# A change to a kernel

A Trainium2 kernel in Tile for eight cores. Each change is traced through the code before it is run; then its result is given, and at the end why.

## The inputs

From the reference program:

~~~python
D_MODEL = 2048
BATCH = 1
SEQ = 256
DEPTH = 1
SSM_EXPAND = 2
D_INNER = SSM_EXPAND * D_MODEL
SSM_HEAD_DIM = 64
SSM_HEADS = D_INNER // SSM_HEAD_DIM
SSM_GROUPS = 8
SSM_HEADS_PER_GROUP = SSM_HEADS // SSM_GROUPS
SSM_STATE = 128
SSM_CONV = 4
SSM_CHUNK = 256
D_XBC = D_INNER + 2 * SSM_GROUPS * SSM_STATE
ATTN_HEAD_DIM = 128
ATTN_HEADS = D_MODEL // ATTN_HEAD_DIM
D_ATTN = ATTN_HEADS * ATTN_HEAD_DIM
MOBA_BLOCK = 256
MOBA_TOPK = 3
MOBA_QCHUNK = 32
REL_BUCKETS = 32
REL_MAX_DIST = 128
D_FF = 5632
FFN_CONV = 3
EPS = 1e-6
IN_SPLITS = (D_INNER, D_XBC, SSM_HEADS, D_ATTN, D_ATTN, D_ATTN, 2 * D_MODEL)
D_IN_PROJ = sum(IN_SPLITS)
kernel_name = "hybrid_ssd_moba_convffn"
_drawn_inputs = setup_float32
def setup_float32(seed: int = 0) -> dict:
    key = jax.random.key(0)
    ks = jax.random.split(key, 24)
    f32 = jnp.float32
    def nrm(k, shape, scale):
        return jax.random.normal(k, shape, f32) * scale
    dt0 = jnp.exp(jax.random.uniform(ks[5], (DEPTH, SSM_HEADS), f32, math.log(1e-3), math.log(1e-1)))
    return {
        "x": nrm(ks[0], (BATCH, SEQ, D_MODEL), 1.0),
        "attn_norm_w": 1.0 + nrm(ks[1], (DEPTH, D_MODEL), 0.02),
        "w_in": nrm(ks[2], (DEPTH, D_MODEL, D_IN_PROJ), D_MODEL ** -0.5),
        "b_gate": nrm(ks[3], (DEPTH, 2 * D_MODEL), 0.02),
        "ssm_conv_w": nrm(ks[4], (DEPTH, SSM_CONV, D_XBC), SSM_CONV ** -0.5),
        "ssm_conv_b": nrm(ks[6], (DEPTH, D_XBC), 0.02),
        "ssm_dt_bias": dt0 + jnp.log(-jnp.expm1(-dt0)),
        "ssm_a_log": jnp.log(jax.random.uniform(ks[7], (DEPTH, SSM_HEADS), f32, 1.0, 16.0)),
        "ssm_d": 1.0 + nrm(ks[8], (DEPTH, SSM_HEADS), 0.1),
        "ssm_norm_w": 1.0 + nrm(ks[9], (DEPTH, D_INNER), 0.02),
        "q_norm_w": 1.0 + nrm(ks[10], (DEPTH, ATTN_HEAD_DIM), 0.02),
        "k_norm_w": 1.0 + nrm(ks[11], (DEPTH, ATTN_HEAD_DIM), 0.02),
        "rel_bias": nrm(ks[12], (REL_BUCKETS, ATTN_HEADS), 0.5),
        "w_ssm_out": nrm(ks[13], (DEPTH, D_INNER, D_MODEL), D_INNER ** -0.5),
        "w_attn_out": nrm(ks[14], (DEPTH, D_ATTN, D_MODEL), D_ATTN ** -0.5),
        "w_out": nrm(ks[15], (DEPTH, D_MODEL, D_MODEL), D_MODEL ** -0.5),
        "ffn_norm_w": 1.0 + nrm(ks[16], (DEPTH, D_MODEL), 0.02),
        "w_up": nrm(ks[17], (DEPTH, D_MODEL, 2 * D_FF), D_MODEL ** -0.5),
        "ffn_conv_w": nrm(ks[18], (DEPTH, FFN_CONV, 2 * D_FF), FFN_CONV ** -0.5),
        "ffn_conv_b": nrm(ks[19], (DEPTH, 2 * D_FF), 0.02),
        "w_down": nrm(ks[20], (DEPTH, D_FF, D_MODEL), D_FF ** -0.5),
    }
def setup_float32(seed=0):
    import zlib
    import numpy as np
    out = dict(_drawn_inputs(seed))
    spreads = {}
    factors = {'attn_norm_w': 3.18,
     'b_gate': 8.0,
     'ssm_conv_b': 3.889,
     'ssm_norm_w': 5.463,
     'q_norm_w': 8.0,
     'k_norm_w': 8.0,
     'ffn_norm_w': 4.356,
     'ffn_conv_b': 4.303,
     'ssm_d': 42.442}
    for name, (base, spread) in spreads.items():
        noise = np.random.default_rng([zlib.crc32(name.encode()), seed]).standard_normal(out[name].shape)
        drawn = base * np.exp(spread * noise) if base else spread * noise
        out[name] = __import__('jax').numpy.asarray(drawn.astype(out[name].dtype))
    for name, factor in factors.items():
        out[name] = (out[name] * factor).astype(out[name].dtype)
    return out
def setup_inputs():
    return {k: jnp.asarray(v).astype(jnp.bfloat16) for k, v in setup_float32(0).items()}
~~~

## The kernel

This version passes the check below. Parts that the changes do not touch are left out, as marked.

~~~python
import math
import ml_dtypes
import numpy as np
import concourse.bass as bass
from concourse import mybir
AX = ("core_a", "core_b", "hbm")
F32 = mybir.dt.float32
BF = mybir.dt.bfloat16
ACT = mybir.ActivationFunctionType
ALU = mybir.AluOpType
D = 2048
S = 256
KT = 16
NEG = -1e30
EPS = 1e-6
OFF_Z, OFF_X = 0, 4096
OFF_B, OFF_C = 8192, 9216
OFF_DT = 10240
OFF_Q = 10304
OFF_K, OFF_V = OFF_Q + 2048, OFF_Q + 4096
OFF_G = OFF_Q + 6144
GROUPS = [list(range(8))]
# ... lines 23 to 35 left out
def _bucket(dist):
    n = np.maximum(dist, 0)
    nf = np.maximum(n, 1).astype(np.float32)
    large = 16 + (np.log(nf / np.float32(16)) / np.float32(math.log(8)) * np.float32(16)).astype(np.int32)
    large = np.minimum(large, 31)
    return np.where(n < 16, n, large)
# ... lines 42 to 58 left out
def kernel(tc, ins, outs):
    nc = tc.nc
    V, A, P, T, SY = nc.vector, nc.scalar, nc.gpsimd, nc.tensor, nc.sync
    out = outs[0]
    c_bf, c_big = _consts()
    d_bf = nc.inline_tensor(c_bf, name="c_bf")
    d_big = nc.inline_tensor(c_big, name="c_big")
    ps_ = SY.partition_id()
    pp_ = P.partition_id()
    def cols(w, off, n, stride):
        return w[0][:, bass.ds(ps_ * stride + off, n)].rearrange("(k p) n -> p k n", p=128)
    from contextlib import ExitStack
    with ExitStack() as root:
        root.enter_context(tc.manual_schedule(engines={mybir.EngineType.PE, mybir.EngineType.Activation, mybir.EngineType.DVE, mybir.EngineType.Pool}))
        const = root.enter_context(tc.tile_pool(name="const", bufs=1))
        wts = root.enter_context(tc.tile_pool(name="wts", bufs=1))
        exch = root.enter_context(tc.tile_pool(name="exch", bufs=1))
        keep = root.enter_context(tc.tile_pool(name="keep", bufs=1))
        dram = root.enter_context(tc.tile_pool(name="dram", bufs=1, space=bass.MemoryType.DRAM))
        pmm = root.enter_context(tc.tile_pool(name="pmm", bufs=4, space=bass.MemoryType.PSUM))
        paux = root.enter_context(tc.tile_pool(name="paux", bufs=4, space=bass.MemoryType.PSUM))
        def mm_ps(name):
            return pmm.tile([128, 512], F32, tag="mm", name=name)
        def aux_ps(name, dt=F32):
            return paux.tile([128, 512 if dt == F32 else 1024], dt, tag="aux", name=name)
        ph1 = ExitStack()
        p1 = ph1.enter_context(tc.tile_pool(name="p1", bufs=1))
        p0 = ph1.enter_context(tc.tile_pool(name="p0", bufs=1))
        wz = p1.tile([128, 256], BF, name="wz")
        V.memset(wz[:], 0.0)
        pw = paux.tile([128, 512], F32, tag="aux", name="ps_warm")
# ... lines 90 to 92 left out
        def after(inst, dep, why):
            tc.add_manual_dep(inst.ins, dep.ins.name, mybir.DependencyInfo(mybir.DependencyClass.Sync, mybir.DependencyReason.DATA), reason=why)
        def wdma(dst, src, depth=3):
            d = SY.dma_start(out=dst, in_=src)
            if len(chain) >= depth:
                after(d, chain[-depth], "bounded weight prefetch depth")
            chain.append(d)
            return d
        cbf = const.tile([128, 512], BF, name="cbf")
        A.dma_start(out=cbf[:], in_=d_bf[:, :])
        ident, ones, maskneg = cbf[:, 0:128], cbf[:, 128:256], cbf[:, 256:384]
        x = p0.tile([128, 2, D], BF, name="x", offset=0)
        xin = ins["x"][0].rearrange("(t p) n -> p t n", p=128)
        v1 = const.tile([16, 128], BF, name="v1")
        A.dma_start(out=v1[:], in_=ins["attn_norm_w"][0].rearrange("(k p) -> k p", p=128))
        def load_x(hf):
            for t in range(2):
                SY.dma_start(out=x[:, t, hf * 1024:(hf + 1) * 1024], in_=xin[:, t, hf * 1024:(hf + 1) * 1024])
        load_x(0)
        cf = const.tile([128, 384], F32, name="cf")
        P.memset(cf[:, 256:384], 1.0)
        P.tensor_copy(cf[:, 0:128], cbf[:, 0:128])
        P.tensor_copy(cf[:, 128:256], cbf[:, 384:512])
        ident_f, triu_f, ones_f = cf[:, 0:128], cf[:, 128:256], cf[:, 256:384]
        va = const.tile([6, 5, 128], BF, name="va")
        dtb = const.tile([128, 2, 8], BF, name="dtb")
        cw = ins["ssm_conv_w"][0]
        cb_ = ins["ssm_conv_b"][0]
        vc = const.tile([8, 128], BF, name="vc")
        qkb = const.tile([128, 2, 128], BF, name="qkb")
        tab = const.tile([64, 2], BF, name="tab")
        cbig = const.tile([128, 1408], BF, name="cbig")
        P.memset(cbig[64:128, 0:1024], 0.0)
        dcol = const.tile([128, 4], BF, name="dcol")
        sel, oh = cbig[:, 0:1024], cbig[0:64, 1024:1408]
        vg = const.tile([6, 128], BF, name="vg")
        xsl = p1.tile([128, 2, 256], BF, name="xsl")
        vb = const.tile([11, 4, 128], BF, name="vb")
        bg = ins["b_gate"][0]
        fw = ins["ffn_conv_w"][0]
        fb = ins["ffn_conv_b"][0]
        P.memset(tab[:], 0.0)
        P.memset(tab[32:64, :], NEG)
        dsk = ins["ssm_d"][0].rearrange("(j q) -> q j", q=2)
        smalls_ = [
            (va[0:4, 0:4, :], cw[:, bass.ds(ps_ * 512, 512)].rearrange("k (j p) -> j k p", p=128)),
            (va[4:5, 0:4, :], cw[:, bass.ds(ps_ * 128 + 4096, 128)].rearrange("k (j p) -> j k p", p=128)),
            (va[5:6, 0:4, :], cw[:, bass.ds(ps_ * 128 + 5120, 128)].rearrange("k (j p) -> j k p", p=128)),
            (va[0:4, 4, :], cb_[bass.ds(ps_ * 512, 512)].rearrange("(j p) -> j p", p=128)),
            (va[4:5, 4, :], cb_[bass.ds(ps_ * 128 + 4096, 128)].rearrange("(j p) -> j p", p=128)),
            (va[5:6, 4, :], cb_[bass.ds(ps_ * 128 + 5120, 128)].rearrange("(j p) -> j p", p=128)),
            (dtb[:, 0, :], ins["ssm_dt_bias"][0].partition_broadcast(128)),
            (dtb[:, 1, :], ins["ssm_a_log"][0].partition_broadcast(128)),
            (cbig[0:64, :], d_big[:, :]),
            (tab[0:32, :], ins["rel_bias"][:, :]),
            (dcol[0:64, :], dsk[0].partition_broadcast(64)),
            (dcol[64:128, :], dsk[1].partition_broadcast(64)),
            (vc[0:4, :], ins["ssm_norm_w"][0].rearrange("(j p) -> j p", p=128)),
            (qkb[:, 0, :], ins["q_norm_w"][0].partition_broadcast(128)),
            (qkb[:, 1, :], ins["k_norm_w"][0].partition_broadcast(128)),
            (vg[0:2, :], bg[bass.ds(ps_ * 256, 256)].rearrange("(j p) -> j p", p=128)),
            (vg[2:4, :], bg[bass.ds(ps_ * 256 + 2048, 256)].rearrange("(j p) -> j p", p=128)),
            (vg[4:6, :], ins["ffn_norm_w"][0].rearrange("(j p) -> j p", p=128)),
            (xsl[:], ins["x"][0][:, bass.ds(ps_ * 256, 256)].rearrange("(t p) n -> p t n", p=128)),
        ]
        for gi, (base, row) in enumerate(((0, 0), (5632, 6))):
            smalls_ += [
                (vb[row:row + 5, 0:3, :], fw[:, bass.ds(ps_ * 704 + base, 640)].rearrange("k (j p) -> j k p", p=128)),
                (vb[row:row + 5, 3, :], fb[bass.ds(ps_ * 704 + base, 640)].rearrange("(j p) -> j p", p=128)),
                (vb[5:6, 0:3, 64 * gi:64 * gi + 64], fw[:, bass.ds(ps_ * 704 + base + 640, 64)].rearrange("k (j p) -> j k p", p=64)),
                (vb[5:6, 3, 64 * gi:64 * gi + 64], fb[bass.ds(ps_ * 704 + base + 640, 64)].rearrange("(j p) -> j p", p=64)),
            ]
        def sdma(n):
            with nc.allow_non_contiguous_dma(reason="few tiny vectors"):
                for _ in range(min(n, len(smalls_))):
                    d, sr = smalls_.pop(0)
                    SY.dma_start(out=d, in_=sr)
        w_in = ins["w_in"]
        def wt(off, shape, name, dt=BF):
            return wts.tile(shape, dt, name=name, offset=off)
        w_dt = const.tile([128, KT, 8], BF, name="w_dt")
        w_xs = wt(0, [128, KT, 512], "w_xs")
        w_b = wt(16384, [128, KT, 128], "w_b")
        w_c = wt(20480, [128, KT, 128], "w_c")
        w_z = wt(24576, [128, KT, 512], "w_z")
        w_q = wt(40960, [128, KT, 256], "w_q")
        w_k = wt(49152, [128, KT, 256], "w_k")
        w_v = wt(57344, [128, KT, 256], "w_v")
        w_g = wt(65536, [128, 2, KT, 256], "w_g")
        for q in range(4):
            wdma(w_xs[:, 4 * q:4 * q + 4, :], cols(w_in, OFF_X, 512, 512)[:, 4 * q:4 * q + 4, :])
            if q == 0:
                load_x(1)
            sdma(2 if q else 0)
            if q == 2:
                wdma(w_dt[:], cols(w_in, OFF_DT, 8, 8))
                sdma(2)
        for q in range(4):
            wdma(w_z[:, 4 * q:4 * q + 4, :], cols(w_in, OFF_Z, 512, 512)[:, 4 * q:4 * q + 4, :])
            sdma(1)
        wdma(w_b[:], cols(w_in, OFF_B, 128, 128))
        sdma(2)
        wdma(w_c[:], cols(w_in, OFF_C, 128, 128))
        for w_, off in ((w_q, OFF_Q), (w_k, OFF_K), (w_v, OFF_V)):
            for q in range(2):
                wdma(w_[:, 8 * q:8 * q + 8, :], cols(w_in, off, 256, 256)[:, 8 * q:8 * q + 8, :])
                sdma(2)
        for b in range(2):
            for q in range(2):
                wdma(w_g[:, b, 8 * q:8 * q + 8, :], cols(w_in, OFF_G + 2048 * b, 256, 256)[:, 8 * q:8 * q + 8, :])
                sdma(2)
        xpad = p1.tile([128, 2, 4, 256], BF, name="xpad")
        onec = const.tile([128, 1], F32, name="onec")
        V.memset(onec[:], 1.0)
        mhalf = const.tile([128, 1], F32, name="mhalf")
        V.memset(mhalf[:], -0.5)
        spl = p1.tile([128, 2, 128], BF, name="spl")
        P.memset(spl[:], 0.0)
        P.memset(xpad[:], 0.0)
        def rsqrt(dst, src, n):
            P.tensor_tensor(dst, src, mhalf[:].to_broadcast([128, n]), ALU.pow)
        anw = const.tile([128, 16], F32, name="anw")
        ssq = p1.tile([128, 2, 2], F32, name="ssq")
        rx = p1.tile([128, 2], F32, name="rx")
        junk = p0.tile([128, 2, 1024], BF, name="junk", offset=8192)
        hT = p1.tile([128, KT, S], BF, name="hT")
        A.activation(junk[:, 0, :], x[:, 0, 0:1024], ACT.Square, accum_out=ssq[:, 0, 0:1])
        def x_T(g):
# ... lines 221 to 229 left out
            for j in range(2):
                k = 2 * g + j
                if g % 2 == 1:
                    A.activation(hT[:, k, :], pt[:, j, :], ACT.Copy, scale=anw[:, k:k + 1])
                else:
                    V.tensor_scalar(hT[:, k, :], pt[:, j, :], anw[:, k:k + 1], None, ALU.mult)
        pxs = [mm_ps(f"ps_xs{j}") for j in range(4)]
        def xs_quarter(q):
            for j in range(4):
                for k in range(4 * q, 4 * q + 4):
                    T.matmul(pxs[j][:, 0:S], lhsT=w_xs[:, k, j * 128:(j + 1) * 128], rhs=hT[:, k, :], start=(k == 0), stop=(k == KT - 1))
# ... lines 241 to 251 left out
        rbx = p1.tile([128, S], F32, name="rbx")
        rxl = p1.tile([128, 2, 128], F32, name="rxl")
        for t in range(2):
            V.tensor_scalar(rxl[:, t, :], ones_f, rx[:, t:t + 1], None, ALU.mult)
        e1s = exch.tile([128, 8, 4, S], BF, name="e1s", offset=0)
        e1a = exch.tile([128, 8, 2, S], BF, name="e1a", offset=16384)
        ctx1 = tc.collective(replica_groups=GROUPS, shared_outs=[e1s[:], e1a[:]], sems=2)
        cc = ctx1.__enter__()
        xsT = p1.tile([128, 4, S], BF, name="xsT")
        bcT = p1.tile([128, 2, S], BF, name="bcT")
        vav = const.tile([128, 40], F32, name="vav")
        cvw = lambda k, j: vav[:, 8 * k + j:8 * k + j + 1]
        cvb = lambda j: vav[:, 32 + j:33 + j]
        def proj(w, ps):
            for k in range(KT):
                T.matmul(ps, lhsT=w(k), rhs=hT[:, k, :], start=(k == 0), stop=(k == KT - 1))
        def conv_a(ps):
            u0 = p1.tile([128, S], F32, tag="u0", name="u0", bufs=4)
            V.tensor_tensor(u0[:], ps, rbx[:], ALU.mult)
            return u0
        def conv_b(j, u0):
            acc = p1.tile([128, S], F32, tag="acc", name="acc", bufs=4)
            A.activation(acc[:], u0[:], ACT.Identity, bias=cvb(j), scale=cvw(3, j))
            return acc
        def conv_c(j, u0, acc):
            for sh in (1, 2, 3):
                V.scalar_tensor_tensor(acc[:, sh:S], u0[:, 0:S - sh], cvw(3 - sh, j), acc[:, sh:S], ALU.mult, ALU.add)
# ... lines 279 to 293 left out
        def conv_pair(js, us, accs):
            for sh in (1, 2, 3):
                for j, u0, acc in zip(js, us, accs):
                    V.scalar_tensor_tensor(acc[:, sh:S], u0[:, 0:S - sh], cvw(3 - sh, j), acc[:, sh:S], ALU.mult, ALU.add)
        u = [None] * 6
        ac = [None] * 6
        dtr = p1.tile([128, 2, 8], F32, name="dtr")
        dt = p1.tile([128, 2, 8], F32, name="dt")
        dte = p1.tile([128, 2, 8], F32, name="dte")
        dtA = p1.tile([128, 2, 8], F32, name="dtA")
        aneg = p1.tile([128, 8], F32, name="aneg")
# ... lines 305 to 320 left out
        acs = p1.tile([128, 2, 8], F32, name="acs")
        nacs = p1.tile([128, 2, 8], F32, name="nacs")
        res = p1.tile([128, 2, 8], F32, name="res")
        def small_acs():
            pac = aux_ps("ps_acs")
            T.matmul(pac[:, 0:8], lhsT=triu_f, rhs=dtA[:, 0, :], start=True, stop=True)
            T.matmul(pac[:, 8:16], lhsT=ones_f, rhs=dtA[:, 0, :], start=True, stop=False)
            T.matmul(pac[:, 8:16], lhsT=triu_f, rhs=dtA[:, 1, :], start=False, stop=True)
            V.tensor_copy(acs[:], pac[:, 0:16].rearrange("p (t h) -> p t h", t=2))
            V.tensor_copy(spl[:, :, 0:8], acs[:])
            V.tensor_scalar(nacs[:], acs[:], -1.0, None, ALU.mult)
            V.tensor_tensor(res[:], acs[:], spl[:, :, 0:8], ALU.subtract)
            V.tensor_copy(spl[:, :, 8:16], res[:])
            V.tensor_tensor(res[:], res[:], spl[:, :, 8:16], ALU.subtract)
            V.tensor_copy(spl[:, :, 16:24], res[:])
        splT = p1.tile([128, S], BF, name="splT")
        def small_spl():
            psp = aux_ps("ps_spl", BF)
            for t in range(2):
                T.transpose(psp[:, 128 * t:128 * t + 128], spl[:, t, :], ident)
            V.tensor_copy(splT[:], psp[:, 0:S])
        def small_x(t):
            pxx = aux_ps(f"ps_X{t}", BF)
            for j in range(4):
                T.transpose(pxx[:, j * 128:(j + 1) * 128], xsT[:, j, t * 128:(t + 1) * 128], ident)
            for j in range(4):
                dst = xpad[:, t, j, :].rearrange("p (q e) -> p q e", q=4)[:, 0::3, :]
                src = pxx[:, j * 128:(j + 1) * 128].rearrange("p (q e) -> p q e", q=2)
                V.tensor_tensor(dst, src, dt[:, t, 2 * j:2 * j + 2].unsqueeze(2).to_broadcast([128, 2, 64]), ALU.mult)
        cbt = p1.tile([128, 384], BF, name="cbt")
        def small_cb():
            pcb = aux_ps("ps_cb")
            T.matmul(pcb[:, 0:256], lhsT=bcT[:, 0, 0:128], rhs=bcT[:, 1, :], start=True, stop=True)
            T.matmul(pcb[:, 256:384], lhsT=bcT[:, 0, 128:256], rhs=bcT[:, 1, 128:256], start=True, stop=True)
            V.tensor_copy(cbt[:], pcb[:, 0:384])
        tabb = const.tile([64, 2, 128], BF, name="tabb")
        tz = p1.tile([128, 2, 384], BF, name="tz")
        tzd = dram.tile([2, 128 * 384], BF, name="tzd")
        bt = p1.tile([128, 2, 256], BF, name="bt")
        nrw = const.tile([128, 8], F32, name="nrw")
        dcf = const.tile([128, 4], F32, name="dcf")
        wbc = const.tile([128, 2, 128], F32, name="wbc")
        nrmw = lambda j: nrw[:, j:j + 1]
        def small_tz():
            for h in range(2):
                P.tensor_copy(tabb[:, h, :], tab[:, h:h + 1].to_broadcast([64, 128]))
            for h in range(2):
                ptz = aux_ps(f"ps_tz{h}")
                T.matmul(ptz[:, 0:384], lhsT=tabb[:, h, :], rhs=oh, start=True, stop=True)
                V.tensor_copy(tz[:, h, :], ptz[:, 0:384])
            for h in range(2):
                P.dma_start(out=tzd[h].rearrange("(p n) -> p n", p=128), in_=tz[:, h, :])
            for h in range(2):
                P.dma_start(out=bt[:, h, :], in_=tzd[h, 127:127 + 128 * 383].rearrange("(p r) -> p r", r=383)[:, 0:256])
        def small_vc():
            pvc = aux_ps("ps_vc", BF)
            T.transpose(pvc[:, 0:4], vc[0:4, :], ident[0:4, 0:4])
            V.tensor_copy(nrw[:, 0:4], pvc[:, 0:4])
            V.tensor_copy(dcf[:], dcol[:])
            V.tensor_scalar(wbc[:, 0, :], qkb[:, 0, :], 128.0 ** -0.5, None, ALU.mult)
            V.tensor_copy(wbc[:, 1, :], qkb[:, 1, :])
        yz = p0.tile([128, 4, S], F32, name="yz", offset=6144)
        ex = p0.tile([128, 8, 384], BF, name="ex", offset=0)
        mx = p0.tile([128, 8, 384], BF, name="mx", offset=10240)
        def decay(h):
            pa = aux_ps(f"ps_al{h}")
            T.matmul(pa[:, 0:256], lhsT=sel[:, h * 128:(h + 1) * 128], rhs=splT[:], start=True, stop=False)
            T.matmul(pa[:, 0:128], lhsT=ident, rhs=maskneg, start=False, stop=True)
            T.matmul(pa[:, 256:384], lhsT=sel[:, h * 128:(h + 1) * 128], rhs=splT[:, 128:256], start=True, stop=False)
            T.matmul(pa[:, 256:384], lhsT=ident, rhs=maskneg, start=False, stop=True)
            A.activation(ex[:, h, 0:256], pa[:, 0:256], ACT.Exp, bias=nacs[:, 0, h:h + 1])
            A.activation(ex[:, h, 256:384], pa[:, 256:384], ACT.Exp, bias=nacs[:, 1, h:h + 1])
        def decay_m(h):
            eng = P if h in (5, 7) else V
            eng.tensor_tensor(mx[:, h, :], ex[:, h, :], cbt[:], ALU.mult)
        qs = p1.tile([128, 2, 4], F32, name="qs")
        sqj = p1.tile([128, 128], BF, name="sqj")
        rx2 = p1.tile([128, 2], F32, name="rx2")
        V.tensor_tensor(rx2[:], rx[:], rx[:], ALU.mult)
        V.tensor_scalar(rx2[:], rx2[:], 1.0 / 128, None, ALU.mult)
        qn = [p1.tile([128, 4, 128], F32, name=f"qn{t}") for t in range(2)]
        qhl = [p1.tile([128, 2, 4, 128], BF, name=f"qhl{t}") for t in range(2)]
        qkT = p1.tile([128, 2, 4, S], BF, name="qkT")
        vtok = p1.tile([128, 2, 256], BF, name="vtok")
        pqk = [None, None]
        def tokproj(t, w, ps, k0=0, k1=KT):
            for k in range(k0, k1):
                T.matmul(ps, lhsT=hT[:, k, t * 128:(t + 1) * 128], rhs=w[:, k, :], start=(k == 0), stop=(k == KT - 1))
        def qk_sq(t, h):
            A.activation(sqj[:], pqk[t][:, h * 128:(h + 1) * 128], ACT.Square, accum_out=qs[:, t, h:h + 1])
        qr = p1.tile([128, 2, 4], F32, name="qr")
        def qk_pow(t):
            V.tensor_scalar(qs[:, t, :], qs[:, t, :], rx2[:, t:t + 1], EPS, ALU.mult, ALU.add)
            rsqrt(qr[:, t, :], qs[:, t, :], 4)
        def qk_apply(t):
            V.tensor_scalar(qr[:, t, :], qr[:, t, :], rx[:, t:t + 1], None, ALU.mult)
            for h in range(4):
                V.scalar_tensor_tensor(qn[t][:, h, :], pqk[t][:, h * 128:(h + 1) * 128], qr[:, t, h:h + 1], wbc[:, h // 2, :], ALU.mult, ALU.mult)
            A.activation(qhl[t][:, 0], qn[t][:], ACT.Copy)
        def qk_lo(t):
            V.tensor_tensor(qhl[t][:, 1], qn[t][:], qhl[t][:, 0], ALU.subtract)
        def qk_T(t):
            ptq = aux_ps(f"ps_qT{t}", BF).rearrange("p (a h n) -> p a h n", a=2, h=4)
            for a in range(2):
                for h in range(4):
                    T.transpose(ptq[:, a, h, :], qhl[t][:, a, h, :], ident)
            for a in range(2):
                V.tensor_copy(qkT[:, a, :, t * 128:(t + 1) * 128], ptq[:, a])
        ysq = p1.tile([128, 4, S], BF, name="ysq")
        yg = p1.tile([128, 4, S], BF, name="yg")
        def ssm_y(j):
            py = aux_ps(f"ps_y{j}")
            for q in range(2):
                h = 2 * j + q
                T.matmul(py[:, 0:256], lhsT=xpad[:, 0, j, q * 128:(q + 1) * 128], rhs=mx[:, h, 0:256], start=(q == 0), stop=False)
                T.matmul(py[:, 128:256], lhsT=xpad[:, 1, j, q * 128:(q + 1) * 128], rhs=mx[:, h, 256:384], start=False, stop=(q == 1))
            V.scalar_tensor_tensor(yz[:, j, :], xsT[:, j, :], dcf[:, j:j + 1], py[:, 0:256], ALU.mult, ALU.add)
        def ssm_y2(j):
            V.tensor_tensor(yz[:, j, :], yz[:, j, :], sz[:, j, :], ALU.mult)
            A.activation(ysq[:, j, :], yz[:, j, :], ACT.Square)
        sz = p1.tile([128, 4, S], BF, name="sz")
        pz = [mm_ps(f"ps_z{j}") for j in range(4)]
        def z_quarter(q):
            for j in range(4):
                for k in range(4 * q, 4 * q + 4):
                    T.matmul(pz[j][:, 0:S], lhsT=w_z[:, k, j * 128:(j + 1) * 128], rhs=hT[:, k, :], start=(k == 0), stop=(k == KT - 1))
# ... lines 447 to 492 left out
        ssm_y2(3)
        tokproj(1, w_k, pqk[1][:, 256:512])
        for h in range(4):
            qk_sq(1, h)
        pv = mm_ps("ps_v")
        tokproj(0, w_v, pv[:, 0:256], 0, 8)
        pyn = aux_ps("ps_yn")
        for t in range(2):
            for j in range(4):
                T.matmul(pyn[:, t:t + 1], lhsT=ysq[:, j, t * 128:(t + 1) * 128], rhs=ones[:, 0:1], start=(j == 0), stop=(j == 3))
        ryc = p1.tile([128, 2], F32, name="ryc")
        V.tensor_scalar(ryc[:], pyn[:, 0:2], 1.0 / 512, EPS, ALU.mult, ALU.add)
        rsqrt(ryc[:], ryc[:], 2)
        tokproj(0, w_v, pv[:, 0:256], 8, 16)
        qk_pow(1)
        ryl = p1.tile([128, 2, 128], F32, name="ryl")
        for t in range(2):
            V.tensor_scalar(ryl[:, t, :], ones_f, ryc[:, t:t + 1], None, ALU.mult)
        tokproj(1, w_v, pv[:, 256:512], 0, 4)
# ... lines 512 to 514 left out
        for j in range(4):
            V.scalar_tensor_tensor(yg[:, j, :], yz[:, j, :], nrmw(j), pry[:, 0:S], ALU.mult, ALU.mult)
        inc_s = cc.remote_dma_broadcast_einops(e1s[:], yg[:], remote_sem=cc.sems[0], repeat="R p m f -> S p R m f")
        qk_apply(0)
        qk_apply(1)
        qk_lo(0)
        qk_lo(1)
        tokproj(1, w_v, pv[:, 256:512], 4, 16)
        for t in range(2):
            A.activation(vtok[:, t, :], pv[:, 256 * t:256 * t + 256], ACT.Copy, scale=rx[:, t:t + 1])
        w_so = wt(0, [128, 32, 256], "w_so")
        w_ao = wt(16384, [128, 16, 256], "w_ao")
        w_o = wt(24576, [128, 16, 256], "w_o")
        w_u1 = wt(32768, [128, 11, 1408], "w_u1")
        w_u0 = wt(82176, [128, 5, 1408], "w_u0")
        kpn = lambda w: w[0].rearrange("(k p) n -> p k n", p=128)
        for q in range(4):
            wdma(w_so[:, 8 * q:8 * q + 8, :], kpn(ins["w_ssm_out"])[:, 8 * q:8 * q + 8, :])
        for q in range(2):
            wdma(w_ao[:, 8 * q:8 * q + 8, :], kpn(ins["w_attn_out"])[:, 8 * q:8 * q + 8, :])
        for q in range(2):
            wdma(w_o[:, 8 * q:8 * q + 8, :], kpn(ins["w_out"])[:, 8 * q:8 * q + 8, :])
        w_up = ins["w_up"]
        for (dst, k0, kn) in ((w_u0, 0, 3), (w_u0, 3, 2), (w_u1, 5, 3), (w_u1, 8, 3), (w_u1, 11, 3), (w_u1, 14, 2)):
            kb = 0 if dst is w_u0 else 5
            d = dst[:, k0 - kb:k0 - kb + kn, :]
            src = lambda off, n: w_up[0][:, bass.ds(ps_ * 704 + off, n)].rearrange("(k p) n -> p k n", p=128)[:, k0:k0 + kn, :]
            wdma(d[:, :, 0:704], src(0, 704))
            wdma(d[:, :, 704:768], src(5632 + 640, 64))
            wdma(d[:, :, 768:1408], src(5632, 640))
        gate = keep.tile([128, 2, 2, S], BF, name="gate")
        hbg = const.tile([128, 4], F32, name="hbg")
        fnc = const.tile([128, 2], F32, name="fnc")
        fnw = lambda j: fnc[:, j:j + 1]
        def small_vg():
            pvg = aux_ps("ps_vg", BF)
            T.transpose(pvg[:, 0:6], vg[:], ident[0:6, 0:6])
            V.tensor_scalar(hbg[:], pvg[:, 0:4], 0.5, None, ALU.mult)
            V.tensor_copy(fnc[:], pvg[:, 4:6])
        def gate_mm(b, m):
            ps = mm_ps(f"ps_g{b}{m}")
            proj(lambda k: w_g[:, b, k, m * 128:(m + 1) * 128], ps[:, 0:S])
            return ps
        def gate_post(b, m, ps):
            gr = p1.tile([128, S], F32, tag="u0", name="gr", bufs=4)
            V.tensor_tensor(gr[:], ps[:, 0:S], rbx[:], ALU.mult)
            A.activation(gr[:], gr[:], ACT.Tanh, bias=hbg[:, 2 * b + m:2 * b + m + 1], scale=0.5)
            P.tensor_scalar(gate[:, b, m, :], gr[:], 0.5, 0.5, ALU.mult, ALU.add)
        ao = p1.tile([128, 2, S], BF, name="ao")
# ... lines 564 to 567 left out
        def scores(h):
            sc[h] = aux_ps(f"ps_sc{h}")
            qh, kh = qkT[:, 0, h, :], qkT[:, 0, 2 + h, :]
            ql, kl = qkT[:, 1, h, :], qkT[:, 1, 2 + h, :]
            for (o0, o1, q0, k1) in segs:
                T.matmul(sc[h][:, o0:o1], lhsT=qh[:, q0:q0 + 128], rhs=kh[:, 0:k1], start=True, stop=False)
                T.matmul(sc[h][:, o0:o1], lhsT=qh[:, q0:q0 + 128], rhs=kl[:, 0:k1], start=False, stop=False)
                T.matmul(sc[h][:, o0:o1], lhsT=ql[:, q0:q0 + 128], rhs=kh[:, 0:k1], start=False, stop=False)
                T.matmul(sc[h][:, o0:o1], lhsT=ident, rhs=bt[:, h, 256 - k1:256], start=False, stop=True)
        def softmax(h):
            pr = p1.tile([128, 384], BF, tag="pr", name="pr", bufs=2)
            st = p1.tile([128, 6], F32, tag="st", name="st", bufs=2)
            for t, (a, b) in enumerate(((0, 128), (128, 384))):
                V.tensor_reduce(st[:, t:t + 1], sc[h][:, a:b], mybir.AxisListType.X, ALU.max, negate=True)
                A.activation(pr[:, a:b], sc[h][:, a:b], ACT.Exp, bias=st[:, t:t + 1], accum_out=st[:, 2 + t:3 + t])
            prs[h] = (pr, st)
        def softmax2(h):
            pr, st = prs[h]
            V.reciprocal(st[:, 4:6], st[:, 2:4])
            for t, (a, b) in enumerate(((0, 128), (128, 384))):
                V.tensor_scalar(pr[:, a:b], pr[:, a:b], st[:, 4 + t:5 + t], None, ALU.mult)
        def probs_T(h):
            pr = prs[h][0]
            ppt = aux_ps(f"ps_pT{h}", BF)
            for b in range(3):
                T.transpose(ppt[:, b * 128:(b + 1) * 128], pr[:, b * 128:(b + 1) * 128], ident)
            prT[h] = p1.tile([128, 384], BF, tag="prT", name="prT", bufs=2)
            V.tensor_copy(prT[h][:], ppt[:, 0:384])
        def attn_out(h):
            po = aux_ps(f"ps_o{h}")
            T.matmul(po[:, 0:256], lhsT=vtok[:, 0, h * 128:(h + 1) * 128], rhs=prT[h][:, 0:256], start=True, stop=False)
            T.matmul(po[:, 128:256], lhsT=vtok[:, 1, h * 128:(h + 1) * 128], rhs=prT[h][:, 256:384], start=False, stop=True)
            A.activation(ao[:, h, :], po[:, 0:256], ACT.Copy)
        HV = 128
        half = lambda hf: slice(hf * HV, hf * HV + HV)
        pop = {}
        def out_ssm(hf, m):
            pop[hf, m] = mm_ps(f"ps_op{hf}{m}")
            for k in range(32):
                T.matmul(pop[hf, m][:, 0:128], lhsT=w_so[:, k, m * 128:(m + 1) * 128], rhs=e1s[:, k // 4, k % 4, half(hf)], start=(k == 0), stop=(k == 31))
        xres = keep.tile([128, 2, S], F32, name="xres")
        vbv = const.tile([128, 64], F32, name="vbv")
        fcw = lambda k, j: vbv[:, 16 * k + j:16 * k + j + 1]
        fcb = lambda j: vbv[:, 48 + j:49 + j]
        def small_late():
            pxr = aux_ps("ps_xr", BF)
            for m in range(2):
                for t in range(2):
                    T.transpose(pxr[:, m * 256 + t * 128:m * 256 + t * 128 + 128], xsl[:, t, m * 128:(m + 1) * 128], ident)
            V.tensor_copy(xres[:], pxr[:, 0:512].rearrange("p (m n) -> p m n", m=2))
            pvb = aux_ps("ps_vb", BF)
            for k in range(4):
                T.transpose(pvb[:, 16 * k:16 * k + 11], vb[:, k, :], ident[0:11, 0:11])
            V.tensor_copy(vbv[:].rearrange("p (k j) -> p k j", k=4)[:, :, 0:11], pvb[:, 0:64].rearrange("p (k j) -> p k j", k=4)[:, :, 0:11])
# ... lines 622 to 654 left out
        p2 = root.enter_context(tc.tile_pool(name="p2", bufs=1, reuse_waits="tile"))
        e2 = [p2.tile([128, 8, 2, HV], BF, name=f"e2{i}") for i in range(2)]
        e3 = [[p2.tile([128, 8, HV], BF, name=f"e3{i}{m}") for m in range(2)] for i in range(2)]
        e3s = [p2.tile([128, 8, 2], BF, name=f"e3s{i}") for i in range(2)]
        ctx2 = tc.collective(replica_groups=GROUPS, shared_outs=[e2[0][:], e2[1][:], e3[0][0][:], e3[0][1][:], e3[1][0][:], e3[1][1][:], e3s[0][:], e3s[1][:]], sems=8)
        cc = ctx2.__enter__()
        ypay = [p2.tile([128, 2, HV], BF, name=f"ypay{i}") for i in range(2)]
        hpay = [p2.tile([128, 2, HV], BF, name=f"hpay{i}") for i in range(2)]
        spay = [p2.tile([128, 2], BF, name=f"spay{i}") for i in range(2)]
        x1 = keep.tile([128, 2, S], F32, name="x1")
        HB = "R p m f -> S p R m f"
        sqx = p2.tile([128, 2, S], BF, name="sqx")
        def out_attn(hf):
            for m in range(2):
                for k in range(16):
                    T.matmul(pop[hf, m][:, 128:256], lhsT=w_ao[:, k, m * 128:(m + 1) * 128], rhs=e1a[:, k // 2, k % 2, half(hf)], start=(k == 0), stop=(k == 15))
                t1 = p2.tile([128, HV], F32, tag="t1", name="t1", bufs=2)
                t2 = p2.tile([128, HV], F32, tag="t2", name="t2", bufs=2)
                V.tensor_tensor(t1[:], pop[hf, m][:, 0:128], gate[:, 0, m, half(hf)], ALU.mult)
                V.tensor_tensor(t2[:], pop[hf, m][:, 128:256], gate[:, 1, m, half(hf)], ALU.mult)
                V.tensor_tensor(ypay[hf][:, m, :], t1[:], t2[:], ALU.add)
            inc = cc.remote_dma_broadcast_einops(e2[hf][:], ypay[hf][:], remote_sem=cc.sems[hf], repeat=HB)
            cc.wait_inc(cc.sems[hf], inc, acquire=[e2[hf][:]])
        def out_w(hf):
            for m in range(2):
                ps = aux_ps(f"ps_wo{hf}{m}")
                for k in range(16):
                    T.matmul(ps[:, 0:128], lhsT=w_o[:, k, m * 128:(m + 1) * 128], rhs=e2[hf][:, k // 2, k % 2, :], start=(k == 0), stop=(k == 15))
                V.tensor_tensor(x1[:, m, half(hf)], ps[:, 0:128], xres[:, m, half(hf)], ALU.add)
                last_h = V.tensor_scalar(hpay[hf][:, m, :], x1[:, m, half(hf)], fnw(m), None, ALU.mult)
                A.activation(sqx[:, m, half(hf)], x1[:, m, half(hf)], ACT.Square)
                inc = cc.remote_dma_broadcast_einops(e3[hf][m][:], hpay[hf][:, m, :], remote_sem=cc.sems[4 + 2 * hf + m], repeat="R p f -> S p R f")
                cc.wait_inc(cc.sems[4 + 2 * hf + m], inc, acquire=[e3[hf][m][:]])
            return last_h
        def out_stat(hf):
            pq = aux_ps(f"ps_sx{hf}")
            for m in range(2):
                T.matmul(pq[:, 0:1], lhsT=sqx[:, m, half(hf)], rhs=ones[:, 0:1], start=(m == 0), stop=(m == 1))
            V.tensor_copy(spay[hf][:, 0:1], pq[:, 0:1])
            V.tensor_tensor(spay[hf][:, 1:2], pq[:, 0:1], spay[hf][:, 0:1], ALU.subtract)
            inc = cc.remote_dma_broadcast_einops(e3s[hf][:], spay[hf][:], remote_sem=cc.sems[2 + hf], repeat="R p f -> S p R f")
            cc.wait_inc(cc.sems[2 + hf], inc, acquire=[e3s[hf][:]])
        rb = p2.tile([128, S], F32, name="rb")
        ssx = p2.tile([128, 2], F32, name="ssx")
        rbl = p2.tile([128, 2, 128], F32, name="rbl")
        def out_r(hf):
            c = ssx[:, hf:hf + 1]
            V.tensor_reduce(c, e3s[hf][:], mybir.AxisListType.XY, ALU.add)
            V.tensor_scalar(c, c, 1.0 / D, EPS, ALU.mult, ALU.add)
            rsqrt(c, c, 1)
            V.tensor_scalar(rbl[:, hf, :], ones_f, c, None, ALU.mult)
        def out_rb(hf):
            prb = aux_ps(f"ps_rb{hf}")
            T.matmul(prb[:, 0:128], lhsT=rbl[:, hf, :], rhs=ident_f, start=True, stop=True)
            A.activation(rb[:, half(hf)], prb[:, 0:128], ACT.Copy)
# ... lines 710 to 714 left out
        e4 = [[exch.tile([128, 8, 3, HV], BF, name=f"e4{i}{p}", offset=12288 * i + 6144 * p) for p in range(2)] for i in range(2)]
        e5 = [p2.tile([128, 8, 256], BF, name=f"e5{i}") for i in range(2)]
        apay = [[p2.tile([128, 3, HV], BF, name=f"apay{i}{p}") for p in range(2)] for i in range(2)]
        for i in range(2):
            P.memset(apay[i][0][64:128, 0, :], 0.0)
        pb = p2.tile([128, 11, S + 2], F32, name="pb")
        P.memset(pb[:, :, 0:2], 0.0)
        JO = (5, 0, 6, 1, 7, 2, 8, 3, 9, 4, 10)
        PIECE = {5: (0, 0), 0: (0, 1), 1: (0, 2), 2: (1, 0), 3: (1, 1), 4: (1, 2)}
        sg = {}
        def up_mm(hf, i):
            j = JO[i]
            ps = mm_ps(f"ps_u{hf}_{j}") if i % 2 == 0 else aux_ps(f"ps_u{hf}_{j}")
            for i_, k in enumerate(list(range(0, KT, 2)) + list(range(1, KT, 2))):
                lw = w_u0[:, k, j * 128:(j + 1) * 128] if k < 5 else w_u1[:, k - 5, j * 128:(j + 1) * 128]
                T.matmul(ps[:, 0:HV], lhsT=lw, rhs=e3[hf][k % 2][:, k // 2, :], start=(i_ == 0), stop=(i_ == KT - 1))
            return ps
        def up_post(hf, i, ps):
            j = JO[i]
            o = 2 + hf * HV
            V.tensor_tensor(pb[:, j, o:o + HV], ps[:, 0:HV], rb[:, hf * HV:hf * HV + HV], ALU.mult)
            ua = p2.tile([128, HV], F32, tag="ua", name="ua", bufs=6)
            A.activation(ua[:], pb[:, j, o:o + HV], ACT.Identity, bias=fcb(j), scale=fcw(2, j))
            ub = p2.tile([128, HV], F32, tag="ub", name="ub", bufs=4)
            A.activation(ub[:], pb[:, j, o - 1:o - 1 + HV], ACT.Copy, scale=fcw(1, j))
            return ua, ub
        def up_post2(hf, i, ua):
            j = JO[i]
            o = 2 + hf * HV
            ua, ub = ua
            V.scalar_tensor_tensor(ua[:], pb[:, j, o - 2:o - 2 + HV], fcw(0, j), ua[:], ALU.mult, ALU.add)
            P.tensor_tensor(ua[:], ua[:], ub[:], ALU.add)
            if j < 5:
                g = p2.tile([128, HV], F32, tag="sg", name="sg", bufs=4)
                A.activation(g[:], ua[:], ACT.Silu)
                sg[j] = g
            elif j > 5:
                pc, sl = PIECE[j - 6]
                P.tensor_tensor(apay[hf][pc][:, sl, :], sg[j - 6][:], ua[:], ALU.mult)
                if j in (7, 10):
                    send_act(hf, pc)
            else:
                g = p2.tile([128, HV], F32, tag="sg", name="sg", bufs=4)
                A.activation(g[0:64, :], ua[0:64, :], ACT.Silu)
                up = p2.tile([128, HV], F32, tag="up5", name="up5", bufs=2)
                A.activation(up[0:64, :], ua[64:128, :], ACT.Copy)
                V.tensor_tensor(apay[hf][0][0:64, 0, :], g[0:64, :], up[0:64, :], ALU.mult)
        def send_act(hf, pc):
            inc = cc.remote_dma_broadcast_einops(e4[hf][pc][:], apay[hf][pc][:], remote_sem=cc.sems[2 * hf + pc], repeat=HB)
            cc.wait_inc(cc.sems[2 * hf + pc], inc, acquire=[e4[hf][pc][:]])
        pend = []
        pend2 = []
        def drain(n_keep):
            while len(pend) > n_keep:
                hf, i, ps = pend.pop(0)
                pend2.append((hf, i, up_post(hf, i, ps)))
                if len(pend2) > 2:
                    up_post2(*pend2.pop(0))
# ... lines 773 to 775 left out
        last_h = out_w(1)
        out_r(0)
        out_rb(0)
        w_d0 = wt(63744, [128, 6, 6, 256], "w_d0")
        w_d1 = wt(0, [128, 2, 6, 256], "w_d1")
        wdv = ins["w_down"][0].rearrange("(c r) n -> c r n", c=8)
        for dst, c0, cn in ((w_d0, 0, 6), (w_d1, 6, 2)):
            for c in range(cn):
                d_ = wdma(dst[:, c, 0:5, :], wdv[c0 + c, 0:640, :].rearrange("(j p) n -> p j n", p=128))
                if c0 + c == 0:
                    after(d_, last_h, "keep the fabric free for the x1 exchange")
            wdma(dst[0:64, :, 5, :], wdv[c0:c0 + cn, 640:704, :].rearrange("c p n -> p c n"))
        for i in range(3, 9):
# ... lines 789 to 792 left out
            if i == 7:
                out_r(1)
        ctx2.__exit__(None, None, None)
        ctx3 = tc.collective(replica_groups=GROUPS, shared_outs=[e4[0][0][:], e4[0][1][:], e4[1][0][:], e4[1][1][:], e5[0][:], e5[1][:]], sems=6)
        cc = ctx3.__enter__()
        for i in range(9, 11):
# ... lines 799 to 807 left out
        for hf in range(2):
            ts_ = slice(hf * HV, hf * HV + HV)
            po = mm_ps(f"ps_dn{hf}")
            for m in range(2):
                T.matmul(po[:, m * 128:(m + 1) * 128], lhsT=x1[:, m, ts_], rhs=ident_f, start=(m == 0), stop=False)
            order = [(r, 5) for r in range(8)] + [(r, j) for j in (0, 1) for r in range(8)] + [(r, j) for j in (2, 3, 4) for r in range(8)]
            for n_, (r, j) in enumerate(order):
                wd = w_d0[:, r] if r < 6 else w_d1[:, r - 6]
                pc, sl = PIECE[j]
                n = 128 if j < 5 else 64
                T.matmul(po[:, 0:256], lhsT=e4[hf][pc][0:n, r, sl, :], rhs=wd[0:n, j, :], start=False, stop=(n_ == 47))
            ob = p2.tile([128, 256], BF, tag="ob", name="ob", bufs=2)
            A.activation(ob[:], po[:, 0:256], ACT.Copy)
            inc = cc.remote_dma_broadcast_einops(e5[hf][:], ob[:], remote_sem=cc.sems[4 + hf], repeat="R p f -> S p R f")
            cc.wait_inc(cc.sems[4 + hf], inc, acquire=[e5[hf][:]])
            SY.dma_start(out=out[0, ts_, :], in_=e5[hf][:].rearrange("p r f -> p (r f)"))
        ctx3.__exit__(None, None, None)
~~~

## The check

Each version is built for the chip and then run in the instruction-level simulator with its race detector on. The run must end, and the outputs must be finite and agree with the reference within bounds. A version can fail by a data race, a semaphore race, a deadlock, NaN or inf, wrong values, a read of memory that it has not written, or a refusal by the build. The simulator fills memory that was never written with NaN and refuses most reads of bytes that still belong to an earlier tile. Tile gives a tile its slot at its first write; tiles of one tag take their slots in the order in which the code first writes them, while other ready work may be reordered; a deadlock over slots is found when the kernel is built.

## Change 1, to the kernel above

~~~diff
--- before.py
+++ after.py
@@ -99,7 +99,7 @@
             chain.append(d)
             return d
         cbf = const.tile([128, 512], BF, name="cbf")
-        A.dma_start(out=cbf[:], in_=d_bf[:, :])
+        A.dma_start(out=cbf[:, 0:128], in_=d_bf[:, 0:128])
         ident, ones, maskneg = cbf[:, 0:128], cbf[:, 128:256], cbf[:, 256:384]
         x = p0.tile([128, 2, D], BF, name="x", offset=0)
         xin = ins["x"][0].rearrange("(t p) n -> p t n", p=128)
@@ -153,14 +153,15 @@
             (vg[0:2, :], bg[bass.ds(ps_ * 256, 256)].rearrange("(j p) -> j p", p=128)),
             (vg[2:4, :], bg[bass.ds(ps_ * 256 + 2048, 256)].rearrange("(j p) -> j p", p=128)),
             (vg[4:6, :], ins["ffn_norm_w"][0].rearrange("(j p) -> j p", p=128)),
-            (xsl[:], ins["x"][0][:, bass.ds(ps_ * 256, 256)].rearrange("(t p) n -> p t n", p=128)),
         ]
         for gi, (base, row) in enumerate(((0, 0), (5632, 6))):
             smalls_ += [
-                (vb[row:row + 5, 0:3, :], fw[:, bass.ds(ps_ * 704 + base, 640)].rearrange("k (j p) -> j k p", p=128)),
-                (vb[row:row + 5, 3, :], fb[bass.ds(ps_ * 704 + base, 640)].rearrange("(j p) -> j p", p=128)),
-                (vb[5:6, 0:3, 64 * gi:64 * gi + 64], fw[:, bass.ds(ps_ * 704 + base + 640, 64)].rearrange("k (j p) -> j k p", p=64)),
-                (vb[5:6, 3, 64 * gi:64 * gi + 64], fb[bass.ds(ps_ * 704 + base + 640, 64)].rearrange("(j p) -> j p", p=64)),
+                (vb[row:row + 2, 0:3, :], fw[:, bass.ds(ps_ * 704 + base, 256)].rearrange("k (j p) -> j k p", p=128)),
+                (vb[row + 2:row + 5, 0:3, :], fw[:, bass.ds(ps_ * 704 + base + 320, 384)].rearrange("k (j p) -> j k p", p=128)),
+                (vb[row:row + 2, 3, :], fb[bass.ds(ps_ * 704 + base, 256)].rearrange("(j p) -> j p", p=128)),
+                (vb[row + 2:row + 5, 3, :], fb[bass.ds(ps_ * 704 + base + 320, 384)].rearrange("(j p) -> j p", p=128)),
+                (vb[5:6, 0:3, 64 * gi:64 * gi + 64], fw[:, bass.ds(ps_ * 704 + base + 256, 64)].rearrange("k (j p) -> j k p", p=64)),
+                (vb[5:6, 3, 64 * gi:64 * gi + 64], fb[bass.ds(ps_ * 704 + base + 256, 64)].rearrange("(j p) -> j p", p=64)),
             ]
         def sdma(n):
             with nc.allow_non_contiguous_dma(reason="few tiny vectors"):
@@ -183,6 +184,7 @@
             wdma(w_xs[:, 4 * q:4 * q + 4, :], cols(w_in, OFF_X, 512, 512)[:, 4 * q:4 * q + 4, :])
             if q == 0:
                 load_x(1)
+                SY.dma_start(out=cbf[:, 128:512], in_=d_bf[:, 128:512])
             sdma(2 if q else 0)
             if q == 2:
                 wdma(w_dt[:], cols(w_in, OFF_DT, 8, 8))
@@ -249,6 +251,7 @@
         V.tensor_tensor(rx[:].unsqueeze(2), ssq[:, :, 0:1], ssq[:, :, 1:2], ALU.add)
         V.tensor_scalar(rx[:], rx[:], 1.0 / D, EPS, ALU.mult, ALU.add)
         rsqrt(rx[:], rx[:], 2)
+        P.tensor_copy(xsl[:], x[:, :, bass.ds(pp_ * 256, 256)])
         rbx = p1.tile([128, S], F32, name="rbx")
         rxl = p1.tile([128, 2, 128], F32, name="rxl")
         for t in range(2):
@@ -505,28 +508,28 @@
         rsqrt(ryc[:], ryc[:], 2)
         tokproj(0, w_v, pv[:, 0:256], 8, 16)
         qk_pow(1)
+        qk_apply(0)
         ryl = p1.tile([128, 2, 128], F32, name="ryl")
         for t in range(2):
             V.tensor_scalar(ryl[:, t, :], ones_f, ryc[:, t:t + 1], None, ALU.mult)
-        tokproj(1, w_v, pv[:, 256:512], 0, 4)
+        qk_apply(1)
+        qk_lo(0)
+        tokproj(1, w_v, pv[:, 256:512])
         pry = aux_ps("ps_ry")
         for t in range(2):
             T.matmul(pry[:, t * 128:(t + 1) * 128], lhsT=ryl[:, t, :], rhs=ident_f, start=True, stop=True)
+        qk_lo(1)
         for j in range(4):
             V.scalar_tensor_tensor(yg[:, j, :], yz[:, j, :], nrmw(j), pry[:, 0:S], ALU.mult, ALU.mult)
         inc_s = cc.remote_dma_broadcast_einops(e1s[:], yg[:], remote_sem=cc.sems[0], repeat="R p m f -> S p R m f")
-        qk_apply(0)
-        qk_apply(1)
-        qk_lo(0)
-        qk_lo(1)
-        tokproj(1, w_v, pv[:, 256:512], 4, 16)
         for t in range(2):
             A.activation(vtok[:, t, :], pv[:, 256 * t:256 * t + 256], ACT.Copy, scale=rx[:, t:t + 1])
         w_so = wt(0, [128, 32, 256], "w_so")
         w_ao = wt(16384, [128, 16, 256], "w_ao")
         w_o = wt(24576, [128, 16, 256], "w_o")
-        w_u1 = wt(32768, [128, 11, 1408], "w_u1")
-        w_u0 = wt(82176, [128, 5, 1408], "w_u0")
+        w_u1 = wt(32768, [128, 16, 768], "w_u1")
+        w_u2 = wt(75776, [128, 16, 384], "w_u2")
+        w_u0 = wt(88064, [128, 16, 256], "w_u0")
         kpn = lambda w: w[0].rearrange("(k p) n -> p k n", p=128)
         for q in range(4):
             wdma(w_so[:, 8 * q:8 * q + 8, :], kpn(ins["w_ssm_out"])[:, 8 * q:8 * q + 8, :])
@@ -535,13 +538,14 @@
         for q in range(2):
             wdma(w_o[:, 8 * q:8 * q + 8, :], kpn(ins["w_out"])[:, 8 * q:8 * q + 8, :])
         w_up = ins["w_up"]
-        for (dst, k0, kn) in ((w_u0, 0, 3), (w_u0, 3, 2), (w_u1, 5, 3), (w_u1, 8, 3), (w_u1, 11, 3), (w_u1, 14, 2)):
-            kb = 0 if dst is w_u0 else 5
-            d = dst[:, k0 - kb:k0 - kb + kn, :]
-            src = lambda off, n: w_up[0][:, bass.ds(ps_ * 704 + off, n)].rearrange("(k p) n -> p k n", p=128)[:, k0:k0 + kn, :]
-            wdma(d[:, :, 0:704], src(0, 704))
-            wdma(d[:, :, 704:768], src(5632 + 640, 64))
-            wdma(d[:, :, 768:1408], src(5632, 640))
+        ucol = lambda off, n: w_up[0][:, bass.ds(ps_ * 704 + off, n)].rearrange("(k p) n -> p k n", p=128)
+        for q in range(2):
+            wdma(w_u1[:, 8 * q:8 * q + 8, 0:320], ucol(0, 320)[:, 8 * q:8 * q + 8, :])
+            wdma(w_u0[:, 8 * q:8 * q + 8, :], ucol(5632, 256)[:, 8 * q:8 * q + 8, :])
+        for q in range(4):
+            wdma(w_u1[:, 4 * q:4 * q + 4, 320:768], ucol(5632 + 256, 448)[:, 4 * q:4 * q + 4, :])
+        for q in range(2):
+            wdma(w_u2[:, 8 * q:8 * q + 8, :], ucol(320, 384)[:, 8 * q:8 * q + 8, :])
         gate = keep.tile([128, 2, 2, S], BF, name="gate")
         hbg = const.tile([128, 4], F32, name="hbg")
         fnc = const.tile([128, 2], F32, name="fnc")
@@ -716,17 +720,23 @@
         e5 = [p2.tile([128, 8, 256], BF, name=f"e5{i}") for i in range(2)]
         apay = [[p2.tile([128, 3, HV], BF, name=f"apay{i}{p}") for p in range(2)] for i in range(2)]
         for i in range(2):
-            P.memset(apay[i][0][64:128, 0, :], 0.0)
+            P.memset(apay[i][0][64:128, 2, :], 0.0)
         pb = p2.tile([128, 11, S + 2], F32, name="pb")
         P.memset(pb[:, :, 0:2], 0.0)
-        JO = (5, 0, 6, 1, 7, 2, 8, 3, 9, 4, 10)
-        PIECE = {5: (0, 0), 0: (0, 1), 1: (0, 2), 2: (1, 0), 3: (1, 1), 4: (1, 2)}
+        JO = (0, 6, 1, 7, 5, 2, 8, 3, 9, 4, 10)
+        PIECE = {0: (0, 0), 1: (0, 1), 5: (0, 2), 2: (1, 0), 3: (1, 1), 4: (1, 2)}
         sg = {}
         def up_mm(hf, i):
             j = JO[i]
             ps = mm_ps(f"ps_u{hf}_{j}") if i % 2 == 0 else aux_ps(f"ps_u{hf}_{j}")
             for i_, k in enumerate(list(range(0, KT, 2)) + list(range(1, KT, 2))):
-                lw = w_u0[:, k, j * 128:(j + 1) * 128] if k < 5 else w_u1[:, k - 5, j * 128:(j + 1) * 128]
+                if j in (6, 7):
+                    lw = w_u0[:, k, (j - 6) * 128:(j - 5) * 128]
+                elif j in (2, 3, 4):
+                    lw = w_u2[:, k, (j - 2) * 128:(j - 1) * 128]
+                else:
+                    o_ = {0: 0, 1: 128, 5: 256, 8: 384, 9: 512, 10: 640}[j]
+                    lw = w_u1[:, k, o_:o_ + 128]
                 T.matmul(ps[:, 0:HV], lhsT=lw, rhs=e3[hf][k % 2][:, k // 2, :], start=(i_ == 0), stop=(i_ == KT - 1))
             return ps
         def up_post(hf, i, ps):
@@ -751,14 +761,15 @@
             elif j > 5:
                 pc, sl = PIECE[j - 6]
                 P.tensor_tensor(apay[hf][pc][:, sl, :], sg[j - 6][:], ua[:], ALU.mult)
-                if j in (7, 10):
+                if j == 10:
                     send_act(hf, pc)
             else:
                 g = p2.tile([128, HV], F32, tag="sg", name="sg", bufs=4)
                 A.activation(g[0:64, :], ua[0:64, :], ACT.Silu)
                 up = p2.tile([128, HV], F32, tag="up5", name="up5", bufs=2)
                 A.activation(up[0:64, :], ua[64:128, :], ACT.Copy)
-                V.tensor_tensor(apay[hf][0][0:64, 0, :], g[0:64, :], up[0:64, :], ALU.mult)
+                V.tensor_tensor(apay[hf][0][0:64, 2, :], g[0:64, :], up[0:64, :], ALU.mult)
+                send_act(hf, 0)
         def send_act(hf, pc):
             inc = cc.remote_dma_broadcast_einops(e4[hf][pc][:], apay[hf][pc][:], remote_sem=cc.sems[2 * hf + pc], repeat=HB)
             cc.wait_inc(cc.sems[2 * hf + pc], inc, acquire=[e4[hf][pc][:]])
@@ -773,18 +784,20 @@
         out_stat(0)
         for i in range(3):
             pend.append((0, i, up_mm(0, i)))
+        out_r(0)
         last_h = out_w(1)
-        out_r(0)
         out_rb(0)
-        w_d0 = wt(63744, [128, 6, 6, 256], "w_d0")
+        w_d0 = wt(57344, [128, 6, 6, 256], "w_d0")
         w_d1 = wt(0, [128, 2, 6, 256], "w_d1")
         wdv = ins["w_down"][0].rearrange("(c r) n -> c r n", c=8)
         for dst, c0, cn in ((w_d0, 0, 6), (w_d1, 6, 2)):
             for c in range(cn):
-                d_ = wdma(dst[:, c, 0:5, :], wdv[c0 + c, 0:640, :].rearrange("(j p) n -> p j n", p=128))
+                d_ = wdma(dst[:, c, 0:2, :], wdv[c0 + c, 0:256, :].rearrange("(j p) n -> p j n", p=128))
                 if c0 + c == 0:
                     after(d_, last_h, "keep the fabric free for the x1 exchange")
-            wdma(dst[0:64, :, 5, :], wdv[c0:c0 + cn, 640:704, :].rearrange("c p n -> p c n"))
+                wdma(dst[:, c, 2:5, :], wdv[c0 + c, 320:704, :].rearrange("(j p) n -> p j n", p=128))
+            wdma(dst[0:64, :, 5, :], wdv[c0:c0 + cn, 256:320, :].rearrange("c p n -> p c n"))
+            P.memset(dst[64:128, :, 5, :], 0.0)
         for i in range(3, 9):
             pend.append((0, i, up_mm(0, i)))
             if i == 3:
@@ -810,12 +823,11 @@
             po = mm_ps(f"ps_dn{hf}")
             for m in range(2):
                 T.matmul(po[:, m * 128:(m + 1) * 128], lhsT=x1[:, m, ts_], rhs=ident_f, start=(m == 0), stop=False)
-            order = [(r, 5) for r in range(8)] + [(r, j) for j in (0, 1) for r in range(8)] + [(r, j) for j in (2, 3, 4) for r in range(8)]
+            order = [(r, j) for j in (0, 1, 5, 2, 3, 4) for r in range(8)]
             for n_, (r, j) in enumerate(order):
                 wd = w_d0[:, r] if r < 6 else w_d1[:, r - 6]
                 pc, sl = PIECE[j]
-                n = 128 if j < 5 else 64
-                T.matmul(po[:, 0:256], lhsT=e4[hf][pc][0:n, r, sl, :], rhs=wd[0:n, j, :], start=False, stop=(n_ == 47))
+                T.matmul(po[:, 0:256], lhsT=e4[hf][pc][:, r, sl, :], rhs=wd[:, j, :], start=False, stop=(n_ == 47))
             ob = p2.tile([128, 256], BF, tag="ob", name="ob", bufs=2)
             A.activation(ob[:], po[:, 0:256], ACT.Copy)
             inc = cc.remote_dma_broadcast_einops(e5[hf][:], ob[:], remote_sem=cc.sems[4 + hf], repeat="R p f -> S p R f")
~~~

### Trace

1. The diff, in order.
 - `cbf`: the ACT DMA now writes columns 0:128 only.
 - `smalls_`: the `xsl` DMA goes; the `vb` rows are re-cut around 256/320 and go from four DMAs per half to six.
 - Weight loop: a new SP DMA writes `cbf[:, 128:512]` at q == 0.
 - `xsl` is filled by a Pool copy from `x` at offset `pp_ * 256`.
 - `qk_apply`/`qk_lo` move ahead of the `yg` send, and `tokproj(1, w_v, ...)` becomes one call.
 - `w_u0` and `w_u1` get new shapes and DMAs, `w_u0` a new offset, and `w_u2` is added.
 - `apay` zeroing, `JO`, `PIECE` and the `lw` choice change.
 - `send_act(hf, 0)` moves to j = 5.
 - `out_r(0)` moves before `out_w(1)`.
 - `w_d0` moves to 57344; the w_down rows are re-cut; rows 64:128 of slice 5 are zeroed.
 - The down-projection order changes and every matmul uses K = 128.

2. Who writes each column of `cbf` before its first read? In code order the first writer is `A.dma_start(out=cbf[:, 0:128], in_=d_bf[:, 0:128])`. Next come the `x` tile, the `v1` load and `load_x(0)`. Then stand these lines, absent from the diff and so unmoved:
 `P.memset(cf[:, 256:384], 1.0)`
 `P.tensor_copy(cf[:, 0:128], cbf[:, 0:128])`
 `P.tensor_copy(cf[:, 128:256], cbf[:, 384:512])`
 The first copy reads columns that the ACT DMA wrote. The second reads columns 384:512, which the ACT DMA no longer covers.

3. Can the new DMA still come first? `SY.dma_start(out=cbf[:, 128:512], in_=d_bf[:, 128:512])` sits in `for q in range(4)` of the `w_xs` loads, after the whole `smalls_` list and after `load_x(1)`. Dependencies are taken from traced order. At the trace of the Pool copy, the only recorded writes to `cbf` are columns 0:128, so the copy gets no wait on a writer of 384:512. When the SP DMA is traced, it overlaps an earlier reader and gets a write-after-read wait. The tracked order is therefore copy first, DMA second. Pool is also under `manual_schedule`, so its copy keeps its place among Pool's own instructions.

4. Could another line write `cbf[:, 384:512]`? The tile is created on the line before the ACT DMA. Every printed line between that DMA and the copy touches `x`, `v1` or `cf`, or only takes views of `cbf`. The omitted lines 90 to 92 precede the tile's creation, so they cannot write it. `const` has bufs=1 and `cbf` has its own name, so no earlier tile under that name supplies data. The 128 columns are unwritten at the read.

5. What follows from the read? `triu_f` is `cf[:, 128:256]`, used in `small_acs` as `lhsT=triu_f` for the prefix sums of `dtA`. With NaN fill, `acs`, `nacs`, `spl` and every decay would become NaN. That is a later consequence; the read of unwritten bytes is met much earlier.

6. Do `ones` and `maskneg` (columns 128:384) suffer too? Printed readers are `ones[:, 0:1]` in the norm sums and `maskneg` in `decay`, both traced after the weight loop. Those read real data. Part of `x_T` is left out; its printed part reads only `pt` and `anw`.

7. Does `xsl` still receive the right values? `xsl` is [128, 2, 256], and `x[:, :, bass.ds(pp_ * 256, 256)]` has the same shape; core 7 ends at column 2048. Both `load_x` halves are traced before it. `x` occupies 0 to 8192 bytes of `p0` and `junk` starts at 8192. The operands are SBUF on Pool, which is legal. `ex` and `yz`, which overlap `x`, are written later and tracked. No fault.

8. Are all small DMAs popped? The list is 18 + 2 × 6 = 30. The calls allow 2 + 4 + 2 = 8 in the `w_xs` loop, 4 for `w_z`, 2 after `w_b`, 12 for q/k/v and 8 for gates: 34. All 30 are issued. Rows: gi = 0 fills 0,1 and 2..4, gi = 1 fills 6,7 and 8..10, and row 5 takes 64 + 64 columns. That matches `JO`.

9. Do the weight regions collide? `w_u1` is 32768 + 24576 = 57344. `w_d0` is 57344 + 18432 = 75776. `w_u2` is 75776 + 12288 = 88064. `w_u0` is 88064 + 8192 = 96256, the old end. They abut without overlap. Content: j = 5 reads `w_u1` 256:384, gate columns 256:320 followed by up columns 256:320, since the second DMA starts at 320 with `5632 + 256`. j = 8 starts at 384, which is up column 320. Consistent with `vb`.

10. Does the first activation send precede its data? `JO` runs 0, 6, 1, 7, 5: j = 6 writes piece 0 slot 0, j = 7 slot 1, j = 5 slot 2 and then sends. `up_post2` pops in order. The send stays at index 4, as with j = 7 before, so its collective context is the same on the printed lines. j = 10 sends piece 1. Slot 2 rows 64:128 are zeroed.

11. Is K = 128 safe in slice 5? `dst[64:128, :, 5, :]` is zeroed and rows 0:64 are loaded, for both tiles. The `e4` rows come from the zeroed `apay` rows. Zero times zero adds nothing. The `order` list has 6 × 8 = 48 entries, so n_ = 47 stops the group.

12. Do the moved `qk` steps or `out_r(0)` read early? `qk_apply(1)` follows `qk_pow(1)`; `qk_pow(0)` lies in omitted lines, already required before. `qk_lo(t)` follows its `qk_apply(t)`. `out_r(0)` follows `out_stat(0)`, which holds the wait for `e3s[0]`. These close.

13. Weighing: the one fault found is the Pool copy of `cbf[:, 384:512]` ahead of the DMA that fills it. Traced order fixes it that way, and it lies in the kernel's first instructions. NaN further on is the second way it could be reported. The forecast is a read of memory never written.

Verdict before the run: it reads memory that it has not written, or goes out of bounds (chance of passing: 4 in 100).

### Result

The version read memory that it had not written, or went out of bounds.

~~~text
concourse.bass_interp.WorkerFailure: Worker process crashed during simulation: 1 (exit code 1), 2 (exit code 1), 3 (exit code 1), 4 (exit code 1), 5 (exit code 1), 6 (exit code 1), 7 (exit code 1), 8 (exit code 1)
Worker 1 raised RuntimeError: Attempt to read data for sbuf tensor cbf_142 (id: 7) accessed memory that's uninitialized
(The other workers' errors are in this exception's `raised`, and on stderr.)
~~~

## Trying a fix

Steps 2 to 4 found this fault. The tensor in the message, `cbf_142`, is `cbf`, whose columns 384:512 the Pool copy into `cf[:, 128:256]` reads unwritten. That copy must be traced after the new SP DMA; placing it there keeps the deferred load.

~~~diff
--- before.py
+++ after.py
@@ -113,5 +113,4 @@
         P.memset(cf[:, 256:384], 1.0)
         P.tensor_copy(cf[:, 0:128], cbf[:, 0:128])
-        P.tensor_copy(cf[:, 128:256], cbf[:, 384:512])
         ident_f, triu_f, ones_f = cf[:, 0:128], cf[:, 128:256], cf[:, 256:384]
         va = const.tile([6, 5, 128], BF, name="va")
@@ -186,4 +185,5 @@
                 load_x(1)
                 SY.dma_start(out=cbf[:, 128:512], in_=d_bf[:, 128:512])
+                P.tensor_copy(cf[:, 128:256], cbf[:, 384:512])
             sdma(2 if q else 0)
             if q == 2:
~~~

The copy now reads 384:512 behind a tracked wait on the SP DMA, and `triu_f` is first read on printed lines much later, in `small_acs`. Pool holds at the copy, but that DMA waits for nothing on Pool, so no cycle forms. No tile or byte is added. The remaining risk is a second fault that the early stop hid, such as the dynamic Pool read of `x` or the new weight layout; their arithmetic closes. Chance of passing: 86 in 100.

The patched version passed the check.

The run confirms that the copy traced behind the SP DMA passes; the patched version was not run on a chip. The patch cures the fault and keeps the whole change. Pool's later `P.memset(spl[:], 0.0)` and `P.memset(xpad[:], 0.0)` now queue behind that load. "must be traced after the new SP DMA" is too strict: leaving 384:512 in the early ACT load would also supply the data.

## Why change 1 failed

Tile takes dependencies from the traced access history, so a reader waits only for writes traced before it. Before the change the whole-tile load `A.dma_start(out=cbf[:], in_=d_bf[:, :])` protected the copy. A chip would be harmed: the order puts the copy before the load, so `triu_f` would hold whatever SBUF held, and the prefix sums would be wrong.

The trace in hindsight. Steps 2 to 4 decided it, and they hold.

The counts of step 8 hold too: in the `w_xs` loop q = 1 pops 2, q = 2 pops 2 + 2 = 4 and q = 3 pops 2, which is 8; `w_z` adds 4, `w_b` 2, q/k/v 6 × 2 = 12 and the gates 4 × 2 = 8. The sum is 34, which covers the 30 entries.

Step 12 rested on left-out lines for `qk_pow(0)`. The failing run settles none of steps 7 to 12; the pass of the patched version supports them in the simulator.

To carry over. When a load of one tile is split and part of it is issued later, list every reader of the moved columns and check that each stands after the new load in code order, because Tile orders a reader only behind writes already traced.
